# A change to a kernel

A Trainium2 kernel in raw Bass. Each change is traced through the code before it is run; then its result is given, and at the end why.

## The inputs

From the reference program:

~~~python
D_MODEL = 1024
BATCH = 1
SEQ = 256
DEPTH = 2
N_MIXERS = 4
D_FF = 2816
NORM_EPS = 1e-6
ROPE_THETA = 500000.0
ROPE_FRACTION = 4
BLOCK = 128
NEG_INF = -1e30
SWA_HEADS = 16
SWA_KV_HEADS = 2
SWA_HEAD_DIM = 64
SWA_WINDOW = 128
GDN_HEADS = 8
GDN_HEAD_DIM = 128
GDN_CONV = 4
GDN_CHUNK = 64
SSD_D_INNER = 2 * D_MODEL
SSD_HEAD_DIM = 64
SSD_HEADS = SSD_D_INNER // SSD_HEAD_DIM
SSD_GROUPS = 4
SSD_STATE = 128
SSD_CONV = 4
SSD_CHUNK = 128
DIL_PATTERN = ((128, 1), (512, 4), (2048, 16))
DIL_HEADS = 16
DIL_KV_HEADS = 4
DIL_HEAD_DIM = 64
kernel_name = "hybrid_interleaved_swa_gdn_ssd_dilated"
~~~

The reference program's inputs, by name, type and shape:

~~~text
x: float32 [1, 256, 1024]
positions: int32 [1, 256]
l0_norms: float32 [6, 1024]
l0_ffn_w_in: float32 [2, 1024, 5632]
l0_ffn_w_out: float32 [2, 2816, 1024]
a_w_in: float32 [1024, 1280]
a_b_in: float32 [1280]
a_sinks: float32 [16]
a_w_out: float32 [1024, 1024]
l1_norms: float32 [6, 1024]
l1_ffn_w_in: float32 [2, 1024, 5632]
l1_ffn_w_out: float32 [2, 2816, 1024]
b_w_in: float32 [1024, 4112]
b_conv_w: float32 [4, 3072]
b_A_log: float32 [8]
b_dt_bias: float32 [8]
b_norm: float32 [128]
b_w_out: float32 [1024, 1024]
l2_norms: float32 [6, 1024]
l2_ffn_w_in: float32 [2, 1024, 5632]
l2_ffn_w_out: float32 [2, 2816, 1024]
c_w_in: float32 [1024, 5152]
c_conv_w: float32 [4, 3072]
c_conv_b: float32 [3072]
c_dt_bias: float32 [32]
c_A_log: float32 [32]
c_D: float32 [32]
c_norm: float32 [2048]
c_w_out: float32 [2048, 1024]
l3_norms: float32 [6, 1024]
l3_ffn_w_in: float32 [2, 1024, 5632]
l3_ffn_w_out: float32 [2, 2816, 1024]
d_w_in: float32 [1024, 4608]
d_w_out: float32 [1024, 1024]
~~~

## The kernel

This version passes the check below. Parts that the changes do not touch are left out, as marked.

~~~python
from contextlib import ExitStack
import numpy as np
import concourse.bass as bass
from concourse import mybir
F32 = mybir.dt.float32
F32R = mybir.dt.float32r
I32 = mybir.dt.int32
ALU = mybir.AluOpType
ACT = mybir.ActivationFunctionType
AX = mybir.AxisListType
P = 128
D = 1024
KT = D // P
TT = 2
S = TT * P
DFF = 2816
EPS = 1e-6
FC = 256
STEPS = DFF // FC
SLOTS = 3
UNIT = 2048
NH, KVH, DH = 16, 2, 64
GQ = NH // KVH
QC, QKVC = NH * DH, (NH + 2 * KVH) * DH
ROT = DH // 4
HALF = ROT // 2
NEG = -1e30
GH, GD = 8, 128
HG = 4
NG = GH // HG
TAPS = 4
CT = 3 * GH
LEVELS = 7
STAGES = ["ffn", "swa", "ffn", "ffn", "gdn", "ffn"]
UNITS = {"ffn": 3 * STEPS, "swa": 9, "gdn": 21}
INPUTS = {"ffn": 1, "swa": 2, "gdn": 2}
UBASE = [sum(UNITS[s] for s in STAGES[:n]) for n in range(len(STAGES) + 1)]
TBASE = [sum(INPUTS[s] for s in STAGES[:n]) for n in range(len(STAGES) + 1)]
TOTAL = UBASE[-1]
FFN_OF = {n: i for i, n in enumerate(n for n, s in enumerate(STAGES) if s == "ffn")}
COEF = [0.5, 1.0, 0.5, 0.5, 1.0, 0.5]
CHUNKS = {1: (1024, "k"), 2: (1536, "k"), 3: (0, "q"), 4: (512, "q"), 5: (2048, "v"), 6: (2560, "v"),
          7: (3072, "z"), 8: (3584, "z")}
PROJ_UNITS = 17
TWO_PI = 2 * np.pi
PI_BELOW = 3.1415925
def build(nc, x, positions, l0_norms, l0_ffn_w_in, l0_ffn_w_out, a_w_in, a_b_in, a_sinks, a_w_out,
# ... lines 48 to 51 left out
    with ExitStack() as ctx:
        def sb(name, shape, dt=F32):
            return ctx.enter_context(nc.sbuf_tensor(name, shape, dt))
        def sem(name):
            return ctx.enter_context(nc.semaphore(name))
# ... lines 57 to 64 left out
        xg = sb("x_gained", [P, TT, D])
# ... lines 66 to 79 left out
        sink = sb("sinks", [P, NH])
        nsink = sb("minus_sinks", [P, NH])
        nm = sb("minus_rowmax", [P, TT, NH])
        rl = sb("row_sums", [P, TT, NH])
        es = sb("exp_sink", [P, TT, NH])
# ... lines 85 to 91 left out
        small = sb("gdn_small", [P, 20, TT, GH])
        PS = ctx.enter_context(nc.psum_tensor("banks", [P, 8, 512], F32))
        def view(at, *shape):
            n = int(np.prod(shape))
            v = arena[:, at:at + n]
            if len(shape) == 2:
                v = v.rearrange("p (a b) -> p a b", a=shape[0])
            if len(shape) == 3:
                v = v.rearrange("p (a b c) -> p a b c", a=shape[0], b=shape[1])
            return v
# ... lines 102 to 106 left out
        kT = view(3072, KVH, S)
        qT = view(3584, NH // 2, S)
        sc = view(5632, 2, 384)
# ... lines 110 to 112 left out
        smask = view(9600, 384)
# ... lines 114 to 128 left out
        NM = view(15360, 2, 512)
# ... lines 130 to 134 left out
        ov = [khat[:, 0, :], vb[:, 0, :]]
# ... lines 136 to 145 left out
        w_hi, w_lo, w_used = sem("w_hi"), sem("w_lo"), sem("w_used")
        ident_built, tables = sem("ident_built"), sem("tables_built")
        xg_ready, xT_ps, xT_hi, xT_lo = sem("xg_ready"), sem("xT_psum"), sem("xT_hi"), sem("xT_lo")
# ... lines 149 to 155 left out
        trig, dve_trig, cw_ps, cw_done = sem("trig"), sem("angles"), sem("conv_w_psum"), sem("conv_w")
        sp_ready, qkv_ready, rope_ready = sem("swa_proj"), sem("qkv_ready"), sem("rope_ready")
        sT_ps, sT_done = sem("qkT_psum"), sem("qkT_done")
        s_ready, s_masked, p_ready = sem("scores_ready"), sem("scores_masked"), sem("probs_ready")
        pT_ps, pT_done, pv_done = sem("probsT_psum"), sem("probsT_done"), sem("pv_done")
        snk_in, es_done, den_done = sem("sink_arg"), sem("exp_sink_done"), sem("den_done")
# ... lines 162 to 180 left out
        osq, oss_done, ro_done = sem("o_squared"), sem("o_sumsq"), sem("o_scale")
        def own(eng, s):
            n = [0]
            def link(ins, wait=True):
                n[0] += 1
                ins.then_inc(s, 1)
                if wait:
                    eng.wait_ge(s, n[0])
                return n[0]
            return link
        def tile_done(eng, t, first, n, used):
            if t == 0:
                eng.wait_ge(first, n)
            else:
                eng.wait_ge(w_used, used)
        def bc(ap, n):
            return ap.unsqueeze(2).to_broadcast([P, ap.shape[1], n])
        def rows(ap, n):
            return ap.unsqueeze(1).to_broadcast([P, n, ap.shape[1]])
        def heads(ap, n=HG):
            return ap.rearrange("p (h d) -> p h d", h=n)
        block = ctx.enter_context(nc.Block())
        @block.sync
        def _(sp):
            def slot(u, c, halves):
                if not (isinstance(u, int) and u < SLOTS):
                    sp.wait_ge(w_lo, u - SLOTS + 1)
                for dst, src in halves(raw[:, c % SLOTS, :]):
                    sp.dma_start(dst, src).then_inc(raw_in[c % SLOTS], 16)
            def up(w, j, k0):
                v = w.rearrange("(k p) (s n) -> p k s n", p=P, s=2)
                at = bass.ds(j * FC, FC)
                return lambda r: [(r.rearrange("p (k s n) -> p k s n", k=4, s=2)[:, :, s, :], v[:, k0:k0 + 4, s, at])
                                  for s in range(2)]
            def down(w, r0):
                return lambda r: [(r[:, k * D:(k + 1) * D], w[bass.ds(r0 + k * P, P), :]) for k in range(2)]
            def block(w, k0, nk, c0, nc_):
                v = w.rearrange("(k p) n -> p k n", p=P)
                h = nk // 2
                return lambda r: [(r[:, q * h * nc_:(q + 1) * h * nc_].rearrange("p (k n) -> p k n", k=h),
                                   v[:, k0 + q * h:k0 + (q + 1) * h, c0:c0 + nc_]) for q in range(2)]
            def ffn(base, wi, wo):
                slot(base, 0, up(wi, 0, 0))
                slot(base + 1, 1, up(wi, 0, 4))
                with sp.Fori(1, STEPS) as j:
                    slot(base + j * 3 - 1, 2, up(wi, j, 0))
                    slot(base + j * 3, 0, up(wi, j, 4))
                    slot(base + j * 3 + 1, 1, down(wo, j * FC - FC))
                slot(base + 3 * STEPS - 1, 2, down(wo, (STEPS - 1) * FC))
# ... lines 230 to 252 left out
        def _(pool):
            link = own(pool, pool_own)
            def gain_load(g):
                src = (l0_norms if g < 6 else l1_norms)[g % 6]
                pool.dma_start(gain[:, g % 2, :], src.partition_broadcast(P)).then_inc(gain_in[g % 2], 16)
            def select(v, op, fill, base, pattern, mult):
                link(pool.affine_select(out=v, in_=v, compare_op=op, fill=fill, base=base, pattern=pattern,
                                        channel_multiplier=mult))
# ... lines 261 to 287 left out
            def power(out, src, scale, shift, n, final=None):
                v = pwv[:, 0:n]
                link(pool.tensor_scalar(v, src, scale, shift, ALU.mult, ALU.add))
                ins = pool.tensor_tensor(out if final is None else v, v, mhalf[:, 0:n], ALU.pow)
                if final is not None:
                    link(ins)
                    ins = pool.tensor_scalar(out, v, final, None, ALU.mult)
                return ins
            def rope_group(t, c0, nh):
                v = qkv[:, t, c0:c0 + nh * DH].rearrange("p (h d) -> p h d", h=nh)
                x1, x2 = v[:, :, 0:HALF], v[:, :, HALF:ROT]
                tm = [rope[:, i, 0:nh * HALF].rearrange("p (h d) -> p h d", h=nh) for i in range(4)]
                c, s = rows(cs[:, t, :], nh), rows(sn[:, t, :], nh)
                pool.tensor_tensor(tm[0], x1, c, ALU.mult)
                pool.tensor_tensor(tm[1], x2, s, ALU.mult)
                pool.tensor_tensor(tm[2], x2, c, ALU.mult)
                link(pool.tensor_tensor(tm[3], x1, s, ALU.mult))
                pool.tensor_tensor(x1, tm[0], tm[1], ALU.subtract)
                return pool.tensor_tensor(x2, tm[2], tm[3], ALU.add)
            def swa():
                pool.wait_ge(trig, 1)
                for g, (c0, nh) in enumerate([(QC, KVH), (0, GQ), (512, GQ)]):
                    for t in range(TT):
                        pool.wait_ge(qkv_ready, 2 * g + t + 1)
                        ins = rope_group(t, c0, nh)
                        if g == 0:
                            link(ins)
                            src = qkv[:, t, QC:QC + P].rearrange("p (k d) -> p k d", k=KVH)
                            for dup in range(2):
                                dst = kdup[:, t, :].rearrange("p (k u d) -> p k u d", k=KVH, u=2)[:, :, dup, :]
                                ins = pool.tensor_copy(dst, src)
                                if dup == 0:
                                    link(ins)
                        ins.then_inc(rope_ready, 1)
                        pool.wait_ge(rope_ready, 2 * g + t + 1)
                pool.wait_ge(s_masked, 2 * NH)
                pool.tensor_tensor(es[:, :, :], nm[:, :, :], rows(sink[:], TT), ALU.add).then_inc(snk_in, 1)
                pool.wait_ge(es_done, 1)
                pool.tensor_tensor(rl[:, :, :], rl[:, :, :], es[:, :, :], ALU.add).then_inc(den_done, 1)
            sm = [small[:, i, :, :] for i in range(20)]
            def fl(i):
                return small[:, i, :, :].rearrange("p t h -> p (t h)")
            def gdn():
# ... lines 331 to 333 left out
                link(pool.tensor_scalar(sm[2], a_, 0.0, -2.0, ALU.max, ALU.mult))
                pool.tensor_tensor(sm[2], a_, sm[2], ALU.add).then_inc(gate_arg, 1)
                pool.wait_ge(gate_exp, 3)
                link(pool.tensor_scalar(sm[4], sm[4], 1.0, None, ALU.add))
                pool.tensor_scalar(sm[5], sm[3], 1.0, None, ALU.add).then_inc(gate_u, 1)
                pool.wait_ge(gate_u, 1)
                link(pool.tensor_scalar(sm[6], sm[5], -1.0, None, ALU.add))
# ... lines 341 to 347 left out
                def decays():
                    pool.wait_ge(gc_done, 2)
                    pool.tensor_tensor(sm[10], sm[10], sm[9], ALU.subtract).then_inc(gdl, 1)
                    pool.wait_ge(gdl, 1)
                    pool.tensor_scalar(sm[13], sm[9], -1.0, None, ALU.mult).then_inc(gdl, 1)
# ... lines 353 to 402 left out
            def base_of_next(n, kind):
                if kind == "gdn":
                    pool.wait_ge(c3["r1"], NG)
                pool.wait_ge(gain_in[0], 16 * (n + 2))
                pool.wait_ge(gain_in[1], 16 * (n + 1))
                pool.tensor_tensor(gpair[kind], gain[:, 0, :], gain[:, 1, :], ALU.mult).then_inc(base_ready, 1)
                pool.wait_ge(xT_ps, 4 * TBASE[n + 1])
                for t in range(TT):
                    pool.tensor_tensor(xg[:, t, :], xs[:, t, :], gain[:, 0, :], ALU.mult).then_inc(base_ready, 1)
# ... lines 412 to 440 left out
        def _(act):
# ... lines 442 to 445 left out
            act.dma_start(bias, a_b_in.partition_broadcast(P)).then_inc(const_in, 16)
            act.dma_start(sink[:], a_sinks.partition_broadcast(P)).then_inc(const_in, 16)
            act.dma_start(alog[:], b_A_log.partition_broadcast(P)).then_inc(const_in, 16)
            act.dma_start(dtb[:], b_dt_bias.partition_broadcast(P)).then_inc(const_in, 16)
            act.dma_start(nrm[:], b_norm.partition_broadcast(P)).then_inc(const_in, 16)
            act.dma_start(cwr[0:TAPS * CT, :], b_conv_w.rearrange("t (c p) -> (t c) p", p=P)).then_inc(const_in, 16)
            def hi(u, c, n=UNIT):
                if isinstance(u, int) and u >= total:
                    return
                third = (u - c % 3) // 3 if isinstance(u, int) else None
                act.wait_ge(raw_in[c % 3], 32 * (third + 1))
                if u >= SLOTS:
                    act.wait_ge(w_used, u - SLOTS + 1)
                act.activation(whi[:, c % 3, 0:n], raw[:, c % 3, 0:n], ACT.Copy).then_inc(w_hi, 1)
            def hi_loop(base, j, c):
                act.wait_ge(raw_in[c % 3], j * 32 + 32 * (base // 3 + c // 3 + 1))
                act.wait_ge(w_used, j * 3 + (base + c - SLOTS + 1))
                act.activation(whi[:, c % 3, :], raw[:, c % 3, :], ACT.Copy).then_inc(w_hi, 1)
            def turned(ti, m):
                t, h = divmod(m, 2)
                act.wait_ge(xT_ps, 4 * ti + m + 1)
                act.activation(xh[:, 4 * h:4 * h + 4, t * P:(t + 1) * P], heads(PS[:, 6 + h, :]),
                               ACT.Copy).then_inc(xT_hi, 1)
            def square_y(n, t):
                tile_done(act, t, y_ready, n + 1, UBASE[n + 1])
                act.wait_ge(xsq, TT * n + t + 1)
                act.activation(junk[:, t, :].rearrange("p (a b) -> p a b", a=2), PS[:, 2 * t:2 * t + 2, :],
                               ACT.Square, accum_out=yss[:, t:t + 1]).then_inc(ysq, 1)
            def enter(n):
                ti = TBASE[n]
                if n:
# ... lines 477 to 482 left out
                    act.activation(junk[:, 0, :].rearrange("p (a b) -> p a b", a=2), PS[:, 0:2, :], ACT.Copy,
                                   scale=yrs[:, 0:1]).then_inc(ys_done, 1)
                else:
                    hi(0, 0)
# ... lines 487 to 501 left out
                def silu(j):
                    for t in range(TT):
                        if t == 0:
                            act.wait_ge(h_ready, j + (STEPS * f + 1))
                        elif isinstance(j, int):
                            act.wait_ge(w_used, base + (3 * j + 1 if j else 2))
                        else:
                            act.wait_ge(w_used, j * 3 + (base + 1))
                        act.activation(sg[:, t, :], PS[:, 4 + t, 0:FC], ACT.Silu,
                                       scale=rstd[:, t:t + 1]).then_inc(silu_done, 1)
                def turn(j, high=hTh[:, :, :]):
                    act.wait_ge(hT_ps, j + (STEPS * f + 1))
                    act.activation(high.rearrange("p k s -> p (k s)"), PS[:, 6, :], ACT.Copy).then_inc(hT_hi, 1)
# ... lines 515 to 535 left out
            def swa(n):
                base = UBASE[n]
                hi(base + 3, 3)
                hi(base + 4, 4)
                hi(base + 5, 5)
                hi(base + 6, 6)
                def turn(e):
                    act.wait_ge(sT_ps, e + 1)
                    if e == 0:
                        act.activation(kT.rearrange("p k s -> p (k s)"), PS[:, 6, :], ACT.Copy).then_inc(sT_done, 1)
                    else:
                        act.activation(qT[:, 2 * e - 2:2 * e, :].rearrange("p k s -> p (k s)"),
                                       PS[:, 6 + e % 2, :], ACT.Copy).then_inc(sT_done, 1)
                turn(0)
                hi(base + 7, 7)
                turn(1)
                turn(2)
                for h in range(NH):
                    if h == 2:
                        turn(3)
                        turn(4)
                    act.wait_ge(s_masked, 2 * h + 2)
                    if h >= 3:
                        act.wait_ge(pT_ps, h - 2)
                    act.activation(pr[:, h % 3, 0:P], sc[:, h % 2, 0:P], ACT.Exp, scale=-1.0,
                                   bias=nm[:, 0, h:h + 1], accum_out=rl[:, 0, h:h + 1])
                    act.activation(pr[:, h % 3, P:384], sc[:, h % 2, P:384], ACT.Exp, scale=-1.0,
                                   bias=nm[:, 1, h:h + 1], accum_out=rl[:, 1, h:h + 1]).then_inc(p_ready, 1)
                act.wait_ge(snk_in, 1)
                act.activation(es[:, :, :], es[:, :, :], ACT.Exp).then_inc(es_done, 1)
                for m in range(4):
                    turned(TBASE[n] + 1, m)
                for c in range(8, 10):
                    hi(base + c, c)
            def gdn(n):
                base = UBASE[n]
                def f(i):
                    return small[:, i, :, :]
                hi(base + 3, 3)
                act.wait_ge(rstd_ready, n + 1)
                for s in range(1, PROJ_UNITS):
                    c = s // 2
                    if s % 2 == 0 and c <= 6:
                        for t in range(TT):
# ... lines 580 to 582 left out
                            act.activation(stage[:, t, :], PS[:, (0 if c % 2 else 2) + t, :], ACT.Copy,
                                           scale=rstd[:, t:t + 1]).then_inc(ch_evac, 1)
                    elif s % 2 == 0:
                        for t in range(TT):
# ... lines 587 to 661 left out
                for t in range(TT):
                    act.wait_ge(c3["o0"] if t == 0 else c3["o1"], NG)
                    act.activation(kbTv[:, t, :], ov[t], ACT.Square).then_inc(osq, 1)
                for m in range(4):
                    turned(TBASE[n] + 1, m)
# ... lines 667 to 674 left out
        def _(pe):
            def mm3(dst, sh, sl, wh, wl, start, stop):
                pe.matmul(dst, sh, wh, start=start, stop=False)
                pe.matmul(dst, sh, wl, start=False, stop=False)
                return pe.matmul(dst, sl, wh, start=False, stop=stop)
            def turn_x(ti, m):
                t, h = divmod(m, 2)
                pe.wait_ge(xg_ready, 4 * ti + m + 1)
                if m >= 2:
                    pe.wait_ge(xT_lo, 4 * ti + m - 1)
                for k in range(4):
                    last = pe.transpose(PS[:, 6 + h, k * P:(k + 1) * P],
                                        xg[:, t, (4 * h + k) * P:(4 * h + k + 1) * P], ident[:])
                last.then_inc(xT_ps, 1)
            def wide(c, t, bank, ncol, nk, k0, start, stop, ks=None):
                wh = whi[:, c % 3, 0:nk * ncol].rearrange("p (k n) -> p k n", k=nk)
                wl = wlo[:, c % 3, 0:nk * ncol].rearrange("p (k n) -> p k n", k=nk)
                for k in ks or range(nk):
                    tok = slice(t * P, (t + 1) * P)
                    last = mm3(bank, xh[:, k0 + k, tok], xl[:, k0 + k, tok], wh[:, k, :], wl[:, k, :],
                               start and k == 0, stop and k == nk - 1)
                return last
            def down(c, t, sh, sl, start, stop, ks=(0, 1)):
                for k in ks:
                    tok = slice(t * P, (t + 1) * P)
                    for h in range(2):
                        cols = slice(k * D + h * 512, k * D + h * 512 + 512)
                        pe.matmul(PS[:, 2 * t + h, :], sh[:, k, tok], whi[:, c % 3, cols],
                                  start=start and k == 0, stop=False)
                        pe.matmul(PS[:, 2 * t + h, :], sh[:, k, tok], wlo[:, c % 3, cols], start=False, stop=False)
                    for h in range(2):
                        cols = slice(k * D + h * 512, k * D + h * 512 + 512)
                        last = pe.matmul(PS[:, 2 * t + h, :], sl[:, k, tok], whi[:, c % 3, cols],
                                         start=False, stop=stop and k == 1)
                return last
            def begin(n):
                ti = TBASE[n]
                if n == 0:
                    turn_x(ti, 0)
                turn_x(ti, 1)
                pe.wait_ge(w_lo, UBASE[n] + 1)
                pe.wait_ge(xT_lo, 4 * ti + 1)
            def turn_next(n):
                if n + 1 < len(stages):
                    turn_x(TBASE[n + 1], 0)
            def ffn(n):
                f, base, ti = FFN_OF[n], UBASE[n], TBASE[n]
                def up(c, t, k0):
                    return wide(c, t, PS[:, 4 + t, :], 512, 4, k0, k0 == 0, k0 == 4)
                def turn(j):
                    pe.wait_ge(g_done, j * 2 + (2 * STEPS * f + 2))
                    for k in range(2):
                        for t in range(TT):
                            last = pe.transpose(PS[:, 6, k * S + t * P:k * S + (t + 1) * P],
                                                gated[:, t, k * P:(k + 1) * P], ident[:])
                    last.then_inc(hT_ps, 1)
                def up_step(j):
                    pe.wait_ge(w_lo, j * 3 + base)
                    for t in range(TT):
                        pe.wait_ge(g_done, j * 2 + (2 * STEPS * f + t - 1))
                        last = up(2, t, 0)
                    last.then_inc(w_used, 1)
                    turn(j - 1)
                    pe.wait_ge(w_lo, j * 3 + (base + 1))
                    up(0, 0, 4).then_inc(h_ready, 1)
                    up(0, 1, 4).then_inc(w_used, 1)
                def step(j, first):
                    up_step(j)
                    pe.wait_ge(w_lo, j * 3 + (base + 2))
                    pe.wait_ge(hT_lo, j + STEPS * f)
                    for t in range(TT):
                        last = down(1, t, hTh, hTl, first, False)
                    last.then_inc(w_used, 1)
                def first_tile():
                    up(0, 0, 0)
                    pe.wait_ge(w_lo, base + 2)
                    pe.wait_ge(xT_lo, 4 * ti + 2)
                    wide(1, 0, PS[:, 4, :], 512, 4, 4, False, False, (0, 1))
                    turn_x(ti, 2)
                    wide(1, 0, PS[:, 4, :], 512, 4, 4, False, True, (2, 3)).then_inc(h_ready, 1)
                    turn_x(ti, 3)
# ... lines 756 to 759 left out
                pe.wait_ge(xT_lo, 4 * ti + 4)
                up(1, 1, 4).then_inc(w_used, 1)
                step(1, True)
                with pe.Fori(2, STEPS - 1) as j:
# ... lines 764 to 772 left out
                pe.wait_ge(hT_lo, STEPS * f + j + 1)
                down(2, 0, lasth, lastl, False, True).then_inc(y_ready, 1)
                down(1, 1, hTh, hTl, False, False).then_inc(w_used, 1)
                down(2, 1, lasth, lastl, False, True, (0,))
                turn_next(n)
                down(2, 1, lasth, lastl, False, True, (1,)).then_inc(w_used, 1)
            def out_proj(n, c0):
                base, ti = UBASE[n], TBASE[n] + 1
                def part(i, t, ks=(0, 1)):
                    pe.wait_ge(xT_lo, 4 * ti + 2 * t + (1 if i < 2 else 2))
                    return down(c0 + i, t, xh[:, 2 * i:2 * i + 2, :], xl[:, 2 * i:2 * i + 2, :], i == 0, i == 3,
                                ks)
                pe.wait_ge(xg_ready, 4 * ti + 4)
                turn_x(ti, 0)
                turn_x(ti, 1)
                for i in range(2):
                    pe.wait_ge(w_lo, base + c0 + i + 1)
                    part(i, 0)
                    if i == 0:
                        turn_x(ti, 2)
                        turn_x(ti, 3)
                    part(i, 1).then_inc(w_used, 1)
                pe.wait_ge(w_lo, base + c0 + 3)
                part(2, 0)
                pe.wait_ge(w_lo, base + c0 + 4)
                part(3, 0).then_inc(y_ready, 1)
                part(2, 1).then_inc(w_used, 1)
                part(3, 1, (0,))
                turn_next(n)
                part(3, 1, (1,)).then_inc(w_used, 1)
            def swa(n):
                base, ti = UBASE[n], TBASE[n]
                vcol = QC + P
                def turn_q(e):
                    for i in range(2):
                        for t in range(TT):
                            pair = 2 * e - 2 + i
                            last = pe.transpose(PS[:, 6 + e % 2, i * S + t * P:i * S + (t + 1) * P],
                                                qkv[:, t, pair * P:(pair + 1) * P], ident[:])
                    last.then_inc(sT_ps, 1)
                kvbank = [PS[:, 4 + t, 0:2 * P] for t in range(TT)]
                begin(n)
                wide(0, 0, kvbank[0], 2 * P, KT, 0, True, False, range(4))
                pe.wait_ge(xT_lo, 4 * ti + 2)
                wide(0, 0, kvbank[0], 2 * P, KT, 0, False, True, range(4, KT)).then_inc(sp_ready, 1)
                pe.wait_ge(w_lo, base + 2)
                pe.wait_ge(ys_done, n)
# ... lines 820 to 822 left out
                turn_x(ti, 3)
                pe.wait_ge(xT_lo, 4 * ti + 3)
                wide(0, 1, kvbank[1], 2 * P, KT, 0, True, False, range(4))
                pe.wait_ge(xT_lo, 4 * ti + 4)
                wide(0, 1, kvbank[1], 2 * P, KT, 0, False, True, range(4, KT)).then_inc(w_used, 1)
                wide(1, 1, PS[:, 1, :], 512, 4, 0, True, False).then_inc(w_used, 1)
                for c in range(2, 5):
                    chunk, h = divmod(c - 1, 2)
# ... lines 831 to 833 left out
                    last = wide(c, 0, PS[:, 2 * chunk, :], 512, 4, 4 * h, h == 0, h == 1)
                    if h:
                        last.then_inc(sp_ready, 1)
                    wide(c, 1, PS[:, 2 * chunk + 1, :], 512, 4, 4 * h, h == 0, h == 1).then_inc(w_used, 1)
                    if c == 3:
                        pe.wait_ge(rope_ready, 2)
                        for kv in range(KVH):
                            for t in range(TT):
# ... lines 842 to 844 left out
                        pe.wait_ge(const_in, 16 * 7)
                        pe.transpose(PS[:, 7, 0:TAPS * CT], cwr[0:TAPS * CT, :],
                                     ident[0:TAPS * CT, 0:TAPS * CT]).then_inc(cw_ps, 1)
                pe.wait_ge(rope_ready, 4)
                pe.wait_ge(cw_done, 1)
                turn_q(1)
                pe.wait_ge(sT_done, 1)
                turn_q(2)
                for step in range(NH + 3):
                    if step == 2:
                        pe.wait_ge(rope_ready, 6)
                        pe.wait_ge(sT_done, 2)
                        turn_q(3)
                        pe.wait_ge(sT_done, 3)
                        turn_q(4)
                    h = step
                    if h < NH:
                        pair, po, kv = h // 2, (h % 2) * DH, h // GQ
                        pe.wait_ge(sT_done, 3 if h < GQ else 5)
                        if h < 2:
                            pe.wait_ge(qkv_ready, 6)
                        else:
                            pe.wait_ge(s_masked, 2 * (h - 1))
                        q, k = qT[po:po + DH, pair, :], kT[po:po + DH, kv, :]
                        pe.matmul(PS[:, h % 2, 0:P], q[:, 0:P], k[:, 0:P], start=True, stop=True)
                        pe.matmul(PS[:, h % 2, P:384], q[:, P:S], k, start=True, stop=True).then_inc(s_ready, 1)
                    g = step - 2
                    if 0 <= g < NH:
                        pe.wait_ge(p_ready, g + 1)
                        if g >= 2:
                            pe.wait_ge(pT_done, g - 1)
# ... lines 876 to 880 left out
                    if g >= 0:
                        pe.wait_ge(pT_done, g + 1)
                        if g == 0:
                            pe.wait_ge(sT_done, 5)
                        kv = g // GQ
                        v = slice(vcol + kv * DH, vcol + (kv + 1) * DH)
                        at = slice((g % GQ) * DH, (g % GQ + 1) * DH)
                        pe.matmul(PS[:, 4 + kv, at], pT[:, g % 2, 0:P], qkv[:, 0, v], start=True, stop=True)
                        pe.matmul(PS[:, 6 + kv, at], pT[:, g % 2, P:2 * P], qkv[:, 0, v], start=True, stop=False)
                        pe.matmul(PS[:, 6 + kv, at], pT[:, g % 2, 2 * P:384], qkv[:, 1, v],
                                  start=False, stop=True).then_inc(pv_done, 1)
                out_proj(n, 5)
            def gdn(n):
                base, ti = UBASE[n], TBASE[n]
                g_flat = small[:, 8, :, :].rearrange("p t h -> p (t h)")
                def col(i):
                    return slice(i * P, (i + 1) * P)
                def four(bank, lhs, rhs, start=True):
                    for i in range(HG):
                        last = pe.matmul(PS[:, bank, col(i)], lhs(i), rhs(i), start=start, stop=True)
                    return last
                def turn_chunk(c):
                    pe.wait_ge(ch_evac, 2 * c)
                    if c > 1:
                        pe.wait_ge(conv_done, 4 * (c - 1))
                    for i in range(4):
                        for t in range(TT):
                            at = (i % 2) * S + t * P
                            last = pe.transpose(PS[:, 6 + i // 2, at:at + P], stage[:, t, col(i)], ident[:])
                        if i % 2:
                            last.then_inc(fT_ready, 1)
# ... lines 912 to 1074 left out
        def _(dve):
            link = own(dve, dve_own)
            def lo(u, c):
                if isinstance(u, int) and u >= total:
                    return
                dve.wait_ge(w_hi, u + 1)
                dve.tensor_tensor(wlo[:, c % 3, :], raw[:, c % 3, :], whi[:, c % 3, :], ALU.subtract).then_inc(w_lo, 1)
            def turned(ti, m):
                t, h = divmod(m, 2)
                dve.wait_ge(xT_hi, 4 * ti + m + 1)
                at = (slice(None), slice(4 * h, 4 * h + 4), slice(t * P, (t + 1) * P))
                dve.tensor_tensor(xl[at], heads(PS[:, 6 + h, :]), xh[at], ALU.subtract).then_inc(xT_lo, 1)
            def scaled(n, t, g, out, h):
                dve.wait_ge(yrs_ready, TT * n + t + 1)
                return link(dve.scalar_tensor_tensor(out=out, in0=PS[:, 2 * t + h, :], scalar=yrs[:, t:t + 1],
                                                     in1=g[:, h * 512:h * 512 + 512], op0=ALU.mult, op1=ALU.mult),
                            wait=False)
# ... lines 1092 to 1120 left out
            def next_input(n, t):
                dve.wait_ge(base_ready, 3 * (n + 1))
                if t:
                    dve.wait_ge(xg_ready, 4 * TBASE[n + 1] + 2)
                made = [scaled(n, t, gpair[stages[n]], tmp[:, h, :], h) for h in range(2)]
                for h in range(2):
                    cols = slice(h * 512, h * 512 + 512)
                    dve.wait_ge(dve_own, made[h])
                    dve.tensor_tensor(xg[:, t, cols], tmp[:, h, :], xg[:, t, cols], ALU.add).then_inc(xg_ready, 1)
# ... lines 1130 to 1169 left out
                def mul(j):
                    for t in range(TT):
                        dve.wait_ge(silu_done, j * 2 + (2 * STEPS * f + t + 1))
                        dve.scalar_tensor_tensor(out=gated[:, t, :], in0=PS[:, 4 + t, FC:2 * FC],
                                                 scalar=rstd[:, t:t + 1], in1=sg[:, t, :],
                                                 op0=ALU.mult, op1=ALU.mult).then_inc(g_done, 1)
                def turn(j, high=hTh[:, :, :], low=hTl[:, :, :]):
                    dve.wait_ge(hT_hi, j + (STEPS * f + 1))
                    flat = "p k s -> p (k s)"
                    dve.tensor_tensor(low.rearrange(flat), PS[:, 6, :], high.rearrange(flat),
                                      ALU.subtract).then_inc(hT_lo, 1)
# ... lines 1181 to 1197 left out
            def swa(n):
                base = UBASE[n]
                scale = -DH ** -0.5
                def rows_out(g, bank, c0, nc_, used):
                    for t in range(TT):
                        tile_done(dve, t, sp_ready, g + 1, used)
                        dve.scalar_tensor_tensor(out=qkv[:, t, c0:c0 + nc_], in0=PS[:, bank(t), 0:nc_],
                                                 scalar=rstd[:, t:t + 1], in1=bias[:, c0:c0 + nc_],
                                                 op0=ALU.mult, op1=ALU.add).then_inc(qkv_ready, 1)
                dve.wait_ge(rstd_ready, n + 1)
                rows_out(0, lambda t: 4 + t, QC, QKVC - QC, base + 1)
                lo(base + 3, 3)
                lo(base + 4, 4)
                rows_out(1, lambda t: t, 0, 512, base + 3)
                lo(base + 5, 5)
                lo(base + 6, 6)
                dve.wait_ge(cw_ps, 1)
                dve.tensor_copy(cw[:], PS[:, 7, 0:TAPS * CT]).then_inc(cw_done, 1)
                rows_out(2, lambda t: 2 + t, 512, 512, base + 5)
                lo(base + 7, 7)
                for step in range(NH + 2):
                    h = step
                    if h < NH:
                        dve.wait_ge(s_ready, h + 1)
                        if h >= 2:
                            dve.wait_ge(p_ready, h - 1)
                        for t, cols in enumerate((slice(0, P), slice(P, 384))):
                            dve.tensor_tensor_reduce(out=sc[:, h % 2, cols], in0=PS[:, h % 2, cols],
                                                     in1=smask[:, cols], scale=scale, scalar=nsink[:, h:h + 1],
                                                     op0=ALU.add, op1=ALU.min,
                                                     accum_out=nm[:, t, h:h + 1]).then_inc(s_masked, 1)
                    g = step - 2
                    if g >= 0:
                        dve.wait_ge(pT_ps, g + 1)
                        dve.tensor_copy(pT[:, g % 2, :], PS[:, 2 + g % 2, 0:384]).then_inc(pT_done, 1)
                dve.wait_ge(den_done, 1)
                link(dve.reciprocal(es[:, :, :], rl[:, :, :]))
                dve.wait_ge(pv_done, NH)
                for t in range(TT):
                    for h in range(2):
                        cols = slice(h * 512, h * 512 + 512)
                        dve.tensor_tensor(heads(xg[:, t, cols], GQ), heads(PS[:, 4 + 2 * t + h, :], GQ),
                                          bc(es[:, t, h * GQ:(h + 1) * GQ], DH), ALU.mult).then_inc(xg_ready, 1)
                for m in range(4):
                    turned(TBASE[n] + 1, m)
                for c in range(8, 10):
                    lo(base + c, c)
            def gdn(n):
                base = UBASE[n]
                def f(i):
                    return small[:, i, :, :]
                dve.wait_ge(rstd_ready, n + 1)
                dve.wait_ge(w_used, base + 2)
                dve.tensor_copy(baT, PS[0:2 * GH, 4, 0:S]).then_inc(ba_cols, 1)
                lo(base + 3, 3)
                for s in range(1, PROJ_UNITS):
# ... lines 1254 to 1361 left out
                    dve.tensor_reduce(small[:, 18, t, :], heads(kbTv[:, t, :], GH), AX.X, ALU.add
                                      ).then_inc(oss_done, 1)
                dve.wait_ge(zn_done, TT)
                for t in range(TT):
                    dve.wait_ge(ro_done, t + 1)
                    link(dve.tensor_tensor(heads(ov[t], GH), heads(ov[t], GH), bc(small[:, 19, t, :], GD), ALU.mult))
                    for h in range(2):
                        cols = slice(h * 512, h * 512 + 512)
                        dve.tensor_tensor(xg[:, t, cols], ov[t][:, cols], zs[:, t, cols], ALU.mult
                                          ).then_inc(xg_ready, 1)
                for m in range(4):
                    turned(TBASE[n] + 1, m)
# ... lines 1374 to 1388 left out
_INS = ["x", "positions", "l0_norms", "l0_ffn_w_in", "l0_ffn_w_out", "a_w_in", "a_b_in", "a_sinks", "a_w_out",
        "l1_norms", "l1_ffn_w_in", "l1_ffn_w_out", "b_w_in", "b_conv_w", "b_A_log", "b_dt_bias", "b_norm", "b_w_out"]
def kernel(**inputs):
# ... lines 1392 to 1397 left out
    for name in _INS:
        a = _np.ascontiguousarray(inputs[name])
        arrays[f"in_{name}"] = a
        args.append(nc.dram_tensor(f"in_{name}", a.shape, _mybir.dt.from_np(a.dtype), kind="ExternalInput").ap())
    o = nc.dram_tensor("out_0", (1, S, D), F32, kind="ExternalOutput").ap()
# ... lines 1403 to 1406 left out
~~~

## The check

Each version is built for the chip and then run in the instruction-level simulator with its race detector on. The run must end, and the outputs must be finite and agree with the reference within bounds. A version can fail by a data race, a semaphore race, a deadlock, NaN or inf, wrong values, a read of memory that it has not written, or a refusal by the build. The simulator fills memory that was never written with NaN and refuses most reads of bytes that still belong to an earlier tile. The race detector takes semaphore waits and drains, with what follows from them, as order. Queue order serves between TensorE's matmuls and transposes, except in the row-tile case below; on another engine it does not order a compute instruction's write after an earlier compute instruction's read, whatever the distance. It also counts as data races, when nothing orders them, two engines on one PSUM bank and 32-partition quadrant, reads included; two matmuls from different row tiles of one tiling mode into one bank and quadrant; and two Pool instructions in which different Q7 cores both read or both write the same 16 partitions, the cores being counted from each operand's start partition. A wait on an engine's compute instruction covers its earlier compute instructions. Most reads of SBUF or PSUM bytes last written under another tensor's name are refused, padding included.

## Change 1, to the kernel above

~~~diff
--- before.py
+++ after.py
@@ -36,7 +36,7 @@
 INPUTS = {"ffn": 1, "swa": 2, "gdn": 2}
 UBASE = [sum(UNITS[s] for s in STAGES[:n]) for n in range(len(STAGES) + 1)]
 TBASE = [sum(INPUTS[s] for s in STAGES[:n]) for n in range(len(STAGES) + 1)]
-TOTAL = UBASE[-1]
+OUT_INPUTS = [TBASE[n] + 1 for n, s in enumerate(STAGES) if s != "ffn"]
 FFN_OF = {n: i for i, n in enumerate(n for n, s in enumerate(STAGES) if s == "ffn")}
 COEF = [0.5, 1.0, 0.5, 0.5, 1.0, 0.5]
 CHUNKS = {1: (1024, "k"), 2: (1536, "k"), 3: (0, "q"), 4: (512, "q"), 5: (2048, "v"), 6: (2560, "v"),
@@ -193,6 +193,8 @@
                 eng.wait_ge(first, n)
             else:
                 eng.wait_ge(w_used, used)
+        def order(ti, m):
+            return (m % 2, m // 2) if ti in OUT_INPUTS else (m // 2, m % 2)
         def bc(ap, n):
             return ap.unsqueeze(2).to_broadcast([P, ap.shape[1], n])
         def rows(ap, n):
@@ -320,10 +322,13 @@
                                     link(ins)
                         ins.then_inc(rope_ready, 1)
                         pool.wait_ge(rope_ready, 2 * g + t + 1)
-                pool.wait_ge(s_masked, 2 * NH)
-                pool.tensor_tensor(es[:, :, :], nm[:, :, :], rows(sink[:], TT), ALU.add).then_inc(snk_in, 1)
-                pool.wait_ge(es_done, 1)
-                pool.tensor_tensor(rl[:, :, :], rl[:, :, :], es[:, :, :], ALU.add).then_inc(den_done, 1)
+                for kv in range(KVH):
+                    hs = slice(kv * GQ, (kv + 1) * GQ)
+                    pool.wait_ge(s_masked, 2 * GQ * (kv + 1))
+                    pool.tensor_tensor(es[:, :, hs], nm[:, :, hs], rows(sink[:, hs], TT), ALU.add
+                                       ).then_inc(snk_in, 1)
+                    pool.wait_ge(es_done, kv + 1)
+                    pool.tensor_tensor(rl[:, :, hs], rl[:, :, hs], es[:, :, hs], ALU.add).then_inc(den_done, 1)
             sm = [small[:, i, :, :] for i in range(20)]
             def fl(i):
                 return small[:, i, :, :].rearrange("p t h -> p (t h)")
@@ -462,7 +467,7 @@
                 act.wait_ge(w_used, j * 3 + (base + c - SLOTS + 1))
                 act.activation(whi[:, c % 3, :], raw[:, c % 3, :], ACT.Copy).then_inc(w_hi, 1)
             def turned(ti, m):
-                t, h = divmod(m, 2)
+                t, h = order(ti, m)
                 act.wait_ge(xT_ps, 4 * ti + m + 1)
                 act.activation(xh[:, 4 * h:4 * h + 4, t * P:(t + 1) * P], heads(PS[:, 6 + h, :]),
                                ACT.Copy).then_inc(xT_hi, 1)
@@ -546,11 +551,18 @@
                     else:
                         act.activation(qT[:, 2 * e - 2:2 * e, :].rearrange("p k s -> p (k s)"),
                                        PS[:, 6 + e % 2, :], ACT.Copy).then_inc(sT_done, 1)
+                def sink_exp(kv):
+                    act.wait_ge(snk_in, kv + 1)
+                    v = es[:, :, kv * GQ:(kv + 1) * GQ]
+                    act.activation(v, v, ACT.Exp).then_inc(es_done, 1)
                 turn(0)
-                hi(base + 7, 7)
                 turn(1)
                 turn(2)
                 for h in range(NH):
+                    if h == 4:
+                        hi(base + 7, 7)
+                    if h == GQ + 1:
+                        sink_exp(0)
                     if h == 2:
                         turn(3)
                         turn(4)
@@ -561,9 +573,9 @@
                                    bias=nm[:, 0, h:h + 1], accum_out=rl[:, 0, h:h + 1])
                     act.activation(pr[:, h % 3, P:384], sc[:, h % 2, P:384], ACT.Exp, scale=-1.0,
                                    bias=nm[:, 1, h:h + 1], accum_out=rl[:, 1, h:h + 1]).then_inc(p_ready, 1)
-                act.wait_ge(snk_in, 1)
-                act.activation(es[:, :, :], es[:, :, :], ACT.Exp).then_inc(es_done, 1)
-                for m in range(4):
+                turned(TBASE[n] + 1, 0)
+                sink_exp(1)
+                for m in range(1, 4):
                     turned(TBASE[n] + 1, m)
                 for c in range(8, 10):
                     hi(base + c, c)
@@ -678,10 +690,10 @@
                 pe.matmul(dst, sh, wl, start=False, stop=False)
                 return pe.matmul(dst, sl, wh, start=False, stop=stop)
             def turn_x(ti, m):
-                t, h = divmod(m, 2)
+                t, h = order(ti, m)
                 pe.wait_ge(xg_ready, 4 * ti + m + 1)
-                if m >= 2:
-                    pe.wait_ge(xT_lo, 4 * ti + m - 1)
+                if t:
+                    pe.wait_ge(xT_lo, 4 * ti + (m if ti in OUT_INPUTS else m - 1))
                 for k in range(4):
                     last = pe.transpose(PS[:, 6 + h, k * P:(k + 1) * P],
                                         xg[:, t, (4 * h + k) * P:(4 * h + k + 1) * P], ident[:])
@@ -776,22 +788,24 @@
                 down(2, 1, lasth, lastl, False, True, (0,))
                 turn_next(n)
                 down(2, 1, lasth, lastl, False, True, (1,)).then_inc(w_used, 1)
-            def out_proj(n, c0):
+            def out_proj(n, c0, turned=False):
                 base, ti = UBASE[n], TBASE[n] + 1
                 def part(i, t, ks=(0, 1)):
-                    pe.wait_ge(xT_lo, 4 * ti + 2 * t + (1 if i < 2 else 2))
+                    pe.wait_ge(xT_lo, 4 * ti + 2 * (i // 2) + t + 1)
                     return down(c0 + i, t, xh[:, 2 * i:2 * i + 2, :], xl[:, 2 * i:2 * i + 2, :], i == 0, i == 3,
                                 ks)
-                pe.wait_ge(xg_ready, 4 * ti + 4)
-                turn_x(ti, 0)
-                turn_x(ti, 1)
+                if not turned:
+                    turn_x(ti, 0)
+                    turn_x(ti, 1)
                 for i in range(2):
                     pe.wait_ge(w_lo, base + c0 + i + 1)
                     part(i, 0)
                     if i == 0:
+                        pe.wait_ge(xg_ready, 4 * ti + 4)
                         turn_x(ti, 2)
+                    part(i, 1).then_inc(w_used, 1)
+                    if i == 0:
                         turn_x(ti, 3)
-                    part(i, 1).then_inc(w_used, 1)
                 pe.wait_ge(w_lo, base + c0 + 3)
                 part(2, 0)
                 pe.wait_ge(w_lo, base + c0 + 4)
@@ -810,6 +824,14 @@
                             last = pe.transpose(PS[:, 6 + e % 2, i * S + t * P:i * S + (t + 1) * P],
                                                 qkv[:, t, pair * P:(pair + 1) * P], ident[:])
                     last.then_inc(sT_ps, 1)
+                def scores(h):
+                    pair, po, kv = h // 2, (h % 2) * DH, h // GQ
+                    pe.wait_ge(sT_done, 3 if h < GQ else 5)
+                    if h >= 2:
+                        pe.wait_ge(s_masked, 2 * (h - 1))
+                    q, k = qT[po:po + DH, pair, :], kT[po:po + DH, kv, :]
+                    pe.matmul(PS[:, h % 2, 0:P], q[:, 0:P], k[:, 0:P], start=True, stop=True)
+                    pe.matmul(PS[:, h % 2, P:384], q[:, P:S], k, start=True, stop=True).then_inc(s_ready, 1)
                 kvbank = [PS[:, 4 + t, 0:2 * P] for t in range(TT)]
                 begin(n)
                 wide(0, 0, kvbank[0], 2 * P, KT, 0, True, False, range(4))
@@ -834,6 +856,11 @@
                     last = wide(c, 0, PS[:, 2 * chunk, :], 512, 4, 4 * h, h == 0, h == 1)
                     if h:
                         last.then_inc(sp_ready, 1)
+                    if c == 4:
+                        pe.wait_ge(sT_done, 3)
+                        pe.wait_ge(qkv_ready, 4)
+                        scores(0)
+                        scores(1)
                     wide(c, 1, PS[:, 2 * chunk + 1, :], 512, 4, 4 * h, h == 0, h == 1).then_inc(w_used, 1)
                     if c == 3:
                         pe.wait_ge(rope_ready, 2)
@@ -845,29 +872,21 @@
                         pe.wait_ge(const_in, 16 * 7)
                         pe.transpose(PS[:, 7, 0:TAPS * CT], cwr[0:TAPS * CT, :],
                                      ident[0:TAPS * CT, 0:TAPS * CT]).then_inc(cw_ps, 1)
-                pe.wait_ge(rope_ready, 4)
-                pe.wait_ge(cw_done, 1)
-                turn_q(1)
-                pe.wait_ge(sT_done, 1)
-                turn_q(2)
-                for step in range(NH + 3):
+                        pe.wait_ge(rope_ready, 4)
+                        pe.wait_ge(cw_done, 1)
+                        turn_q(1)
+                        pe.wait_ge(sT_done, 1)
+                        turn_q(2)
+                for step in range(2, NH + 3):
                     if step == 2:
                         pe.wait_ge(rope_ready, 6)
                         pe.wait_ge(sT_done, 2)
                         turn_q(3)
                         pe.wait_ge(sT_done, 3)
                         turn_q(4)
-                    h = step
-                    if h < NH:
-                        pair, po, kv = h // 2, (h % 2) * DH, h // GQ
-                        pe.wait_ge(sT_done, 3 if h < GQ else 5)
-                        if h < 2:
-                            pe.wait_ge(qkv_ready, 6)
-                        else:
-                            pe.wait_ge(s_masked, 2 * (h - 1))
-                        q, k = qT[po:po + DH, pair, :], kT[po:po + DH, kv, :]
-                        pe.matmul(PS[:, h % 2, 0:P], q[:, 0:P], k[:, 0:P], start=True, stop=True)
-                        pe.matmul(PS[:, h % 2, P:384], q[:, P:S], k, start=True, stop=True).then_inc(s_ready, 1)
+                        pe.wait_ge(qkv_ready, 6)
+                    if step < NH:
+                        scores(step)
                     g = step - 2
                     if 0 <= g < NH:
                         pe.wait_ge(p_ready, g + 1)
@@ -889,7 +908,12 @@
                         pe.matmul(PS[:, 6 + kv, at], pT[:, g % 2, P:2 * P], qkv[:, 0, v], start=True, stop=False)
                         pe.matmul(PS[:, 6 + kv, at], pT[:, g % 2, 2 * P:384], qkv[:, 1, v],
                                   start=False, stop=True).then_inc(pv_done, 1)
-                out_proj(n, 5)
+                    if step == NH - 1:
+                        pe.wait_ge(xg_ready, 4 * ti + 6)
+                        turn_x(ti + 1, 0)
+                    if step == NH:
+                        turn_x(ti + 1, 1)
+                out_proj(n, 5, True)
             def gdn(n):
                 base, ti = UBASE[n], TBASE[n]
                 g_flat = small[:, 8, :, :].rearrange("p t h -> p (t h)")
@@ -1080,7 +1104,7 @@
                 dve.wait_ge(w_hi, u + 1)
                 dve.tensor_tensor(wlo[:, c % 3, :], raw[:, c % 3, :], whi[:, c % 3, :], ALU.subtract).then_inc(w_lo, 1)
             def turned(ti, m):
-                t, h = divmod(m, 2)
+                t, h = order(ti, m)
                 dve.wait_ge(xT_hi, 4 * ti + m + 1)
                 at = (slice(None), slice(4 * h, 4 * h + 4), slice(t * P, (t + 1) * P))
                 dve.tensor_tensor(xl[at], heads(PS[:, 6 + h, :]), xh[at], ALU.subtract).then_inc(xT_lo, 1)
@@ -1198,8 +1222,26 @@
             def swa(n):
                 base = UBASE[n]
                 scale = -DH ** -0.5
-                def rows_out(g, bank, c0, nc_, used):
+                def masked(h):
+                    dve.wait_ge(s_ready, h + 1)
+                    if h >= 2:
+                        dve.wait_ge(p_ready, h - 1)
+                    for t, cols in enumerate((slice(0, P), slice(P, 384))):
+                        dve.tensor_tensor_reduce(out=sc[:, h % 2, cols], in0=PS[:, h % 2, cols],
+                                                 in1=smask[:, cols], scale=scale, scalar=nsink[:, h:h + 1],
+                                                 op0=ALU.add, op1=ALU.min,
+                                                 accum_out=nm[:, t, h:h + 1]).then_inc(s_masked, 1)
+                def normed(kv):
+                    hs = slice(kv * GQ, (kv + 1) * GQ)
+                    dve.wait_ge(den_done, kv + 1)
+                    link(dve.reciprocal(es[:, :, hs], rl[:, :, hs]))
+                    dve.wait_ge(pv_done, GQ * (kv + 1))
                     for t in range(TT):
+                        dve.tensor_tensor(heads(xg[:, t, kv * 512:kv * 512 + 512], GQ),
+                                          heads(PS[:, 4 + 2 * t + kv, :], GQ), bc(es[:, t, hs], DH), ALU.mult
+                                          ).then_inc(xg_ready, 1)
+                def rows_out(g, bank, c0, nc_, used, tiles=range(TT)):
+                    for t in tiles:
                         tile_done(dve, t, sp_ready, g + 1, used)
                         dve.scalar_tensor_tensor(out=qkv[:, t, c0:c0 + nc_], in0=PS[:, bank(t), 0:nc_],
                                                  scalar=rstd[:, t:t + 1], in1=bias[:, c0:c0 + nc_],
@@ -1213,33 +1255,27 @@
                 lo(base + 6, 6)
                 dve.wait_ge(cw_ps, 1)
                 dve.tensor_copy(cw[:], PS[:, 7, 0:TAPS * CT]).then_inc(cw_done, 1)
-                rows_out(2, lambda t: 2 + t, 512, 512, base + 5)
-                lo(base + 7, 7)
-                for step in range(NH + 2):
-                    h = step
-                    if h < NH:
-                        dve.wait_ge(s_ready, h + 1)
-                        if h >= 2:
-                            dve.wait_ge(p_ready, h - 1)
-                        for t, cols in enumerate((slice(0, P), slice(P, 384))):
-                            dve.tensor_tensor_reduce(out=sc[:, h % 2, cols], in0=PS[:, h % 2, cols],
-                                                     in1=smask[:, cols], scale=scale, scalar=nsink[:, h:h + 1],
-                                                     op0=ALU.add, op1=ALU.min,
-                                                     accum_out=nm[:, t, h:h + 1]).then_inc(s_masked, 1)
+                rows_out(2, lambda t: 2 + t, 512, 512, base + 5, (0,))
+                masked(0)
+                masked(1)
+                rows_out(2, lambda t: 2 + t, 512, 512, base + 5, (1,))
+                for step in range(2, NH + 2):
+                    if step == 6:
+                        lo(base + 7, 7)
+                    if step < NH:
+                        masked(step)
                     g = step - 2
                     if g >= 0:
                         dve.wait_ge(pT_ps, g + 1)
                         dve.tensor_copy(pT[:, g % 2, :], PS[:, 2 + g % 2, 0:384]).then_inc(pT_done, 1)
-                dve.wait_ge(den_done, 1)
-                link(dve.reciprocal(es[:, :, :], rl[:, :, :]))
-                dve.wait_ge(pv_done, NH)
-                for t in range(TT):
-                    for h in range(2):
-                        cols = slice(h * 512, h * 512 + 512)
-                        dve.tensor_tensor(heads(xg[:, t, cols], GQ), heads(PS[:, 4 + 2 * t + h, :], GQ),
-                                          bc(es[:, t, h * GQ:(h + 1) * GQ], DH), ALU.mult).then_inc(xg_ready, 1)
-                for m in range(4):
-                    turned(TBASE[n] + 1, m)
+                    if step == GQ + 4:
+                        normed(0)
+                    if step == NH:
+                        turned(TBASE[n] + 1, 0)
+                turned(TBASE[n] + 1, 1)
+                normed(1)
+                turned(TBASE[n] + 1, 2)
+                turned(TBASE[n] + 1, 3)
                 for c in range(8, 10):
                     lo(base + c, c)
             def gdn(n):
@@ -1362,11 +1398,12 @@
                     dve.tensor_reduce(small[:, 18, t, :], heads(kbTv[:, t, :], GH), AX.X, ALU.add
                                       ).then_inc(oss_done, 1)
                 dve.wait_ge(zn_done, TT)
-                for t in range(TT):
-                    dve.wait_ge(ro_done, t + 1)
-                    link(dve.tensor_tensor(heads(ov[t], GH), heads(ov[t], GH), bc(small[:, 19, t, :], GD), ALU.mult))
-                    for h in range(2):
-                        cols = slice(h * 512, h * 512 + 512)
+                for hg in range(NG):
+                    hs, cols = slice(hg * HG, hg * HG + HG), slice(hg * 512, hg * 512 + 512)
+                    for t in range(TT):
+                        dve.wait_ge(ro_done, t + 1)
+                        link(dve.tensor_tensor(heads(ov[t][:, cols]), heads(ov[t][:, cols]),
+                                               bc(small[:, 19, t, hs], GD), ALU.mult))
                         dve.tensor_tensor(xg[:, t, cols], ov[t][:, cols], zs[:, t, cols], ALU.mult
                                           ).then_inc(xg_ready, 1)
                 for m in range(4):
~~~

### Trace

**Step 1. Hunks in order.**
- `TOTAL` goes and `OUT_INPUTS` comes. TBASE is [0,1,3,4,5,7,8], so OUT_INPUTS = [2, 6].
- `order(ti, m)`: for out inputs (t,h) = (m%2, m//2), otherwise as before.
- Pool swa: sink work is split per kv (es, rl, snk_in, es_done, den_done).
- ACT: `turned` uses `order`; `hi(base+7)` moves to h==4; `sink_exp(0)` sits at h==9 and `sink_exp(1)` after `turned` 0.
- PE: `turn_x` order and xT_lo wait; `out_proj` waits; `scores(0)`, `scores(1)` inside c==4; turn_q(1), turn_q(2) under c==3; turn_x 0 and 1 inside the step loop (bank 6).
- DVE: `turned`; `masked`, `normed`, `rows_out(..., tiles)`; loop from step 2.
- DVE gdn: output loop goes half-major.

**Step 2. Names.** Does any printed line use `TOTAL`? The printed guards are `u >= total`, lower case, whose definition lies in left-out lines. Whether a left-out line names `TOTAL` is not visible; nothing printed needs it.

**Step 3. PE at c==3, moved waits.** The block now waits `rope_ready, 4` and `cw_done, 1` before unit 4. Can this cycle? rope_ready 4 needs qkv_ready 4; DVE's `rows_out(1, ...)` needs sp_ready 2 (c==2) and w_used base+3, both issued. DVE then does `lo(base+5)` and `lo(base+6)` before copying cw. hi(base+6) needs w_used base+4, which `wide(3,1)` increments before the c==3 block. ACT reaches turn(0) after hi(base+6), with no wait on unit 5, because hi(base+7) moved away. turn_q(1) enters bank 7 after cw_done; turn_q(2) enters bank 6 after sT_done 1. No cycle.

**Step 4. Early scores.** c=4 gives chunk 1, h 1: banks 2 and 3. `scores(0)` and `scores(1)` write banks 0 and 1, last read by rows_out(1); `pe.wait_ge(qkv_ready, 4)` covers both tiles. sT_done 3 covers kT and query pairs 0–3. On DVE, `rows_out(2,...,(0,))` needs sp_ready 3, incremented before scores; masked(0), masked(1) need s_ready 1, 2; then tile 1 waits w_used base+5, from `wide(4,1)`, which waits on none of these. rows_out reads bank 2 while PE writes 0, 1 and 3. Row tiles: even heads use po 0 and bank 0, odd heads po 64 and bank 1, so two row tiles never share a bank.

The old qkv_ready 6 wait protected banks 2 and 3 from the probability transposes. It now stands at step 2, before g=0. That is early enough. The sc writes could already overlap rope group 2 before, since the old wait named only qkv_ready 6 and rope_ready 6 came at step 2.

**Step 5. hi/lo of unit 7.** hi(base+7) at h==4 needs w_used base+5, long done. lo at DVE step 6 needs w_hi base+8; ACT reaches it after exp(3). DVE's masked(5) has already waited for p_ready 4. Counter order 7, 8, 9 is kept.

**Step 6. Sink halves.** Pool waits s_masked 16, that is heads 0–7, all of `nm[:, :, 0:8]`. ACT at h==9 waits snk_in 1; Pool needs only masked(7), which needs p_ready 6. es_done 1 comes after exps 0–8 on ACT, so Pool's rl[0:8] add follows the accumulations into it. ACT then writes rl columns 9–15, and Pool's second es write is columns 8–15, while DVE's reciprocal writes es 0–7. All disjoint bytes. Waits of 1 then 2 on snk_in, es_done and den_done each see one incrementing engine. Shapes [P,2,8] agree with `rows(sink[:, hs], TT)`.

**Step 7. normed(0), step 12.** It reads banks 4 and 6 after pv_done 8. PV for g=7 is at PE step 10 and DVE already has s_ready 13. PV from g=8 goes to banks 5 and 7, so there is no collision. The xg writes follow PE's reads of the swa input, through pv_done. xg_ready becomes 4·ti+5, +6.

**Step 8. Transposes in the loop.** At step 15 `pe.wait_ge(xg_ready, 4 * ti + 6)` clears both readers of bank 6 before turn_x(ti+1,0) writes it. With T = ti+1, at step 16 turn_x(T,1) has t=1, so it waits xT_lo 4T+1. DVE gives that at its step 16, after copying g=14, whose pT_ps 15 PE issues earlier in step 16. It needs ACT's turned 0, after exp(15): s_masked 32 from DVE step 15 and pT_ps 13 from PE step 14. No cycle. PE step 17 then lets DVE copy g=15, and PE step 18 waits pT_done 16, which DVE gives.

After its loop DVE does turned 1, needing ACT past sink_exp(1): snk_in 2 needs only s_masked 32 and Pool's finished first half. normed(1) needs den_done 2 and pv_done 16, both reachable.

**Step 9. out_proj for swa.** part(0,0) writes banks 0 and 1, whose last reader masked(15) is covered by p_ready 16; banks 2 and 3 by pT_done 16. xg_ready 4T+4 covers normed(1)'s reads of bank 7 before turn_x(T,2). part(0,1) needs xT_lo 4T+2. turn_x(T,3) waits xT_lo 4T+3, given by turned 2. part(i,t) waits 2*(i//2)+t+1, exactly (t, half) in the new order. hi(base+8) needs w_used base+6, from part(0,1), before turn_x 3. turn_next writes bank 6 after part(3,1) has waited xT_lo 4T+4. xh and xl are overwritten only after PE's in-order projections, through xT_ps.

Pool's base_of_next writes xg after xT_ps 4·TBASE[n+1], so all four transposes have finished reading.

**Step 10. gdn.** The dropped xg_ready 4T+4 before turn_x 0: could bank 6 still be read? xg_ready 4T+1 is issued by DVE after `zn_done, TT` and after the oss reductions, which follow ACT squares waiting on c3 o0 and o1. The o and z work is finished by then; bank use inside left-out gdn lines is not visible. DVE emits (0,0), (1,0), (0,1), (1,1), matching m=0..3. `heads(ov[t][:, cols])` is [P,4,128] and `bc(small[:, 19, t, hs], GD)` the same; `link` orders the in-place product before its read. turn_x(T,1) waits xT_lo 4T+1, given after DVE's xg writes; turn_x(T,3) after part(0,1), which needs no later lo than before.

**Step 11. Weighing.** No fault was found. The riskiest new access is turn_x(ti+1,0) into bank 6 while attention for the second kv group runs; it is closed by `pe.wait_ge(xg_ready, 4 * ti + 6)`. What remains open is unseen gdn bank use and a possible unseen use of `TOTAL`. The forecast is that the version passes.

Verdict before the run: it passes the check (chance of passing: 87 in 100).

### Result

The version passed the check.

## Why change 1 passed

A near version deadlocked:

~~~text
DeadlockException: Deadlock detected!
simulate(): machine quiescent with 25 timeline(s) still parked — deadlock:
  core 0 I-1141: parked on SemWait { wait: SyncWait { sync_type: semaphore, id: 116, ant_name: Some("xT_psum"), wait_mode: sem_ge_imm, wait_value: Some(10), wait_reg: None }, receive_overhead_ns: 8 }
  core 0 I-2641: parked on SemWait { wait: SyncWait { sync_type: semaphore, id: 118, ant_name: Some("xT_lo"), wait_mode: sem_ge_imm, wait_value: Some(9), wait_reg: None }, receive_overhead_ns: 29 }
[cut]
~~~

From that version to this one:

~~~diff
--- before.py
+++ after.py
@@ -1271,5 +1271,6 @@
                     if step == GQ + 4:
                         normed(0)
-                turned(TBASE[n] + 1, 0)
+                    if step == NH:
+                        turned(TBASE[n] + 1, 0)
                 turned(TBASE[n] + 1, 1)
                 normed(1)
~~~

The place where it could most easily have broken is `turn_x(ti + 1, 1)`, issued at the end of PE step 16. In swa `ti` is 1, so this call has index 2 and m 1. It waits for `xT_lo` 9 before transposing into bank 6.

Only DVE's `turned(TBASE[n] + 1, 0)` can raise that count to 9. `if step == NH:` puts it in DVE step 16, after the copy for g=14. That copy needs `pT_ps` 15, which PE's step 16 gives before it parks. ACT's `turned` 0 follows exp(15), which needs `s_masked` 32 and `pT_ps` 13, both available. PE then goes on to step 17.

In the near version the call stood after the loop, behind step 17's `dve.wait_ge(pT_ps, g + 1)` with g=15, a wait for 16. PE gives that sixteenth increment only in its own step 17, after the parked `turn_x`. Each engine therefore waited on the other.

The message fits. I-2641 waits on `xT_lo` for 9, likely PE's transpose. I-1141 waits on `xT_psum` for 10, likely ACT's `turned` with m=1, which needs that transpose.

The rule comes from the code: each engine meets its waits in program order, so the call that satisfies a wait must not stand behind work that the waiting engine has yet to issue.

On a chip. No chip run of this version is shown, and a pass in the simulator leaves that open.

The trace in hindsight. The forecast was right. Step 8 decided it: it places DVE's `turned` 0 at step 16, after the copy of g=14, and traces both engines through steps 17 and 18. Its phrase "both readers of bank 6" is false: of the two products in `normed(0)`, t=0 reads bank 4 and only t=1 reads bank 6. The wait for `xg_ready` 4·ti+6 does cover that second product.

Step 3 is false where it says "with no wait on unit 5": `hi(base + 5, 5)` precedes turn(0) and waits for that unit's raw load. What moved away with `hi(base + 7, 7)` is the wait for `w_used` base+5, the release of unit base+4. The reason given there is false too: before the change `hi(base + 7, 7)` already stood after `turn(0)`, so its move frees `turn(1)` and `turn(2)`, on which `scores(0)` waits through `sT_done` 3.

Step 11 ranks the bank 6 write as the riskiest access and cites `xg_ready`, whereas the near run shows the `xT_lo` wait to be a point that broke.

The pass settles, for the check, the two open doubts: unseen gdn bank use in step 10 and a possible unseen `TOTAL` in step 2. Both rested on left-out lines.

To carry over. When a change moves a transpose with its own wait into its engine's pipelined loop, find the step at which the releasing call runs, and check that every wait before that call can be met by what the parked engine has already issued.
